# MLA attention rework: first-layer residual parked in DRAM, stacked rotary score operands, gate and weighted sum computed in transposed layout

A Trainium2 kernel in Tile, reviewed for correctness before it was run.

## The reference

~~~python
import jax, jax.numpy as jnp
from jax import lax
import numpy as np
D_MODEL = 2048
BATCH = 1
SEQ = 256
DEPTH = 2
CHUNK = 64
N_MIXERS = 2
N_A = (DEPTH + N_MIXERS - 1) // N_MIXERS
N_B = DEPTH // N_MIXERS
NORM_EPS = 1e-6
SGU_BLOCK = 128
SGU_WIDTH = 2 * D_MODEL
SGU_GROUPS = 16
SGU_GROUP_DIM = SGU_WIDTH // SGU_GROUPS
MLA_HEADS = 16
Q_LORA_RANK = 448
KV_LORA_RANK = 512
QK_NOPE_DIM = 128
QK_ROPE_DIM = 64
V_HEAD_DIM = 128
MLA_WIDTH = MLA_HEADS * V_HEAD_DIM
ROPE_THETA = 10000.0
Q_BLOCK = 128
kernel_name = "hybrid_sgu_mla_adaln_sandwich"
def rms_norm(x, g):
    xf = x.astype(jnp.float32)
    y = xf * lax.rsqrt(jnp.mean(xf * xf, axis=-1, keepdims=True) + NORM_EPS)
    return (y * g.astype(jnp.float32)).astype(x.dtype)
def layer_norm(x, g):
    xf = x.astype(jnp.float32)
    mu = jnp.mean(xf, axis=-1, keepdims=True)
    var = jnp.mean(jnp.square(xf - mu), axis=-1, keepdims=True)
    return ((xf - mu) * lax.rsqrt(var + NORM_EPS) * g.astype(jnp.float32)).astype(x.dtype)
def apply_rope(x, cos, sin):
    xf = x.astype(jnp.float32)
    x1, x2 = jnp.split(xf, 2, axis=-1)
    return jnp.concatenate([x1 * cos - x2 * sin, x1 * sin + x2 * cos], axis=-1).astype(x.dtype)
def sgu_mixer(h, w_in, norm_g, w_s, b_s, w_out):
    B, S, _ = h.shape
    u, v, z = jnp.split(h @ w_in, 3, axis=-1)
    u = jax.nn.gelu(u, approximate=False)
    v = layer_norm(jax.nn.gelu(v, approximate=False), norm_g)
    t_chunk = jnp.arange(SGU_BLOCK) // CHUNK
    mask = (t_chunk[None, :] <= t_chunk[:, None]).astype(w_s.dtype)
    w = w_s * mask[None]
    vb = v.reshape(B, S // SGU_BLOCK, SGU_BLOCK, SGU_GROUPS, SGU_GROUP_DIM)
    vm = jnp.einsum('gts,bnsgc->bntgc', w, vb) + b_s.T[:, :, None]
    y = u * vm.reshape(B, S, SGU_WIDTH) * jax.nn.silu(z)
    return y @ w_out
def chunk_causal_attention(q_nope, q_rope, k_nope, k_rope, v):
    B, S, H, _ = q_nope.shape
    nqb = S // Q_BLOCK
    scale = (QK_NOPE_DIM + QK_ROPE_DIM) ** -0.5
    k_chunk = jnp.arange(S) // CHUNK
    def to_blocks(t):
        return jnp.moveaxis(t.reshape(B, nqb, Q_BLOCK, *t.shape[2:]), 1, 0)
    def one_block(args):
        idx, qn, qr = args
        s = (jnp.einsum('bqhd,bkhd->bhqk', qn, k_nope)
             + jnp.einsum('bqhd,bkd->bhqk', qr, k_rope)).astype(jnp.float32) * scale
        q_chunk = (idx * Q_BLOCK + jnp.arange(Q_BLOCK)) // CHUNK
        mask = k_chunk[None, :] <= q_chunk[:, None]
        p = jax.nn.softmax(jnp.where(mask, s, -1e30), axis=-1).astype(v.dtype)
        return jnp.einsum('bhqk,bkhd->bqhd', p, v)
    out = lax.map(one_block, (jnp.arange(nqb), to_blocks(q_nope), to_blocks(q_rope)))
    return jnp.moveaxis(out, 0, 1).reshape(B, S, H, V_HEAD_DIM)
def mla_mixer(h, w_in, q_norm_g, kv_norm_g, w_uq, w_ukv, w_out):
    B, S, _ = h.shape
    o1 = Q_LORA_RANK
    o2 = o1 + KV_LORA_RANK
    o3 = o2 + QK_ROPE_DIM
    cq, ckv, k_rope, z = jnp.split(h @ w_in, [o1, o2, o3], axis=-1)
    q = (rms_norm(cq, q_norm_g) @ w_uq).reshape(B, S, MLA_HEADS, QK_NOPE_DIM + QK_ROPE_DIM)
    kv = (rms_norm(ckv, kv_norm_g) @ w_ukv).reshape(B, S, MLA_HEADS, QK_NOPE_DIM + V_HEAD_DIM)
    q_nope, q_rope = q[..., :QK_NOPE_DIM], q[..., QK_NOPE_DIM:]
    k_nope, v = kv[..., :QK_NOPE_DIM], kv[..., QK_NOPE_DIM:]
    pos = jnp.arange(S, dtype=jnp.float32)
    inv_freq = ROPE_THETA ** (-jnp.arange(0, QK_ROPE_DIM, 2, dtype=jnp.float32) / QK_ROPE_DIM)
    ang = pos[:, None] * inv_freq[None, :]
    cos, sin = jnp.cos(ang), jnp.sin(ang)
    q_rope = apply_rope(q_rope, cos[:, None, :], sin[:, None, :])
    k_rope = apply_rope(k_rope, cos, sin)
    o = chunk_causal_attention(q_nope, q_rope, k_nope, k_rope, v)
    y = o.reshape(B, S, MLA_WIDTH) * jax.nn.silu(z)
    return y @ w_out
def setup_inputs(seed: int = 0) -> dict:
    key = jax.random.key(seed)
    ks = jax.random.split(key, 17)
    f32 = jnp.float32
    D = D_MODEL
    def nrm(k, shape, s):
        return jax.random.normal(k, shape, f32) * s
    def gain(k, shape):
        return 1.0 + 0.05 * jax.random.normal(k, shape, f32)
    mla_in_cols = Q_LORA_RANK + KV_LORA_RANK + QK_ROPE_DIM + MLA_WIDTH
    return {
        'x': nrm(ks[0], (BATCH, SEQ, D), 1.0),
        'c': nrm(ks[1], (BATCH, D), 1.0),
        'ada_w': nrm(ks[2], (DEPTH, D, 3 * D), 0.5 * D ** -0.5),
        'ada_b': nrm(ks[3], (DEPTH, 3 * D), 0.01),
        'pre_g': gain(ks[4], (DEPTH, D)),
        'post_g': gain(ks[5], (DEPTH, D)),
        'sgu_w_in': nrm(ks[6], (N_A, D, 3 * SGU_WIDTH), D ** -0.5),
        'sgu_norm_g': gain(ks[7], (N_A, SGU_WIDTH)),
        'sgu_w_s': nrm(ks[8], (N_A, SGU_GROUPS, SGU_BLOCK, SGU_BLOCK), SGU_BLOCK ** -0.5),
        'sgu_b_s': gain(ks[9], (N_A, SGU_GROUPS, SGU_BLOCK)),
        'sgu_w_out': nrm(ks[10], (N_A, SGU_WIDTH, D), SGU_WIDTH ** -0.5),
        'mla_w_in': nrm(ks[11], (N_B, D, mla_in_cols), D ** -0.5),
        'mla_q_norm_g': gain(ks[12], (N_B, Q_LORA_RANK)),
        'mla_kv_norm_g': gain(ks[13], (N_B, KV_LORA_RANK)),
        'mla_w_uq': nrm(ks[14], (N_B, Q_LORA_RANK, MLA_HEADS * (QK_NOPE_DIM + QK_ROPE_DIM)), Q_LORA_RANK ** -0.5),
        'mla_w_ukv': nrm(ks[15], (N_B, KV_LORA_RANK, MLA_HEADS * (QK_NOPE_DIM + V_HEAD_DIM)), KV_LORA_RANK ** -0.5),
        'mla_w_out': nrm(ks[16], (N_B, MLA_WIDTH, D), MLA_WIDTH ** -0.5),
    }
def reference(x, c, ada_w, ada_b, pre_g, post_g, sgu_w_in, sgu_norm_g, sgu_w_s, sgu_b_s, sgu_w_out,
              mla_w_in, mla_q_norm_g, mla_kv_norm_g, mla_w_uq, mla_w_ukv, mla_w_out):
    cond = jax.nn.silu(c)
    for i in range(DEPTH):
        mod = cond @ ada_w[i] + ada_b[i]
        shift, scale, gate = jnp.split(mod, 3, axis=-1)
        h = rms_norm(x, pre_g[i]) * (1 + scale[:, None, :]) + shift[:, None, :]
        j = i // N_MIXERS
        if i % N_MIXERS == 0:
            y = sgu_mixer(h, sgu_w_in[j], sgu_norm_g[j], sgu_w_s[j], sgu_b_s[j], sgu_w_out[j])
        else:
            y = mla_mixer(h, mla_w_in[j], mla_q_norm_g[j], mla_kv_norm_g[j], mla_w_uq[j], mla_w_ukv[j], mla_w_out[j])
        x = x + gate[:, None, :] * rms_norm(y, post_g[i])
    return x
_drawn_inputs = setup_inputs
def setup_inputs(seed=0):
    import zlib
    import numpy as np
    out = dict(_drawn_inputs(seed))
    spreads = {}
    factors = {'ada_b': 3.098,
     'sgu_norm_g': 5.971,
     'sgu_b_s': 4.974,
     'mla_q_norm_g': 8.0,
     'mla_kv_norm_g': 3.875}
    for name, (base, spread) in spreads.items():
        noise = np.random.default_rng([zlib.crc32(name.encode()), seed]).standard_normal(out[name].shape)
        drawn = base * np.exp(spread * noise) if base else spread * noise
        out[name] = __import__('jax').numpy.asarray(drawn.astype(out[name].dtype))
    for name, factor in factors.items():
        out[name] = (out[name] * factor).astype(out[name].dtype)
    return out
~~~

## The kernel before

This version passed the check below.

Parts that the change does not touch are left out, as marked.

~~~python
from contextlib import ExitStack
import concourse.bass as bass
import concourse.tile as tile
from concourse import bass_utils, mybir
from concourse._compat import with_exitstack
from concourse.masks import make_identity
F32 = mybir.dt.float32
F32R = mybir.dt.float32r
AF = mybir.ActivationFunctionType
ALU = mybir.AluOpType
AX = mybir.AxisListType
PSUM = bass.MemoryType.PSUM
P = 128
D = 2048
KD = D // P
S = 256
NB = S // P
EPS = 1e-6
CH = 64
NOPE = 128
ROPE = 64
VD = 128
QR = 448
KVR = 512
HK = QR - 3 * P
NEG = -1e30
STEPS = ((0, 2, 0), (2, 2, 24), (4, 2, 45), (6, 2, 78), (8, 4, 115), (12, 4, 162))
AHEAD = 4
XAT = 8
APART = 1
WAT = 12
TAT = 15
NAT = 12
ON_PE = (1, 3, 5, 7, 9, 11)
SPG = 2
LAG2 = 4
MUL = 3
AHEAD0 = 2
RAMP = 15
# ... lines 40 to 42 left out
LAG = 6
LAG1 = 7
PRE = 4
WSLOTS = (0, 2, 4, 6)
PLAN = "e1 e1 e1 e1 T00 T01 s1 F00 F01 H00 L00 H01 e1 e1 L01 T02 T03 g1 c1 F02 H02 c1 g1 g1 L02 s1 c1 c1 g1 c1 F03 c1 g1 H03 g1 L03 T11 s1 T10 F11 F10 H10 L10 g1 s1 b1 H11 b1 L11 T12 F12 H12 L12 s1 T13 b1 F13 H13 b1 b1 b1 L13 b1"
RAW_BUFS = 6
SPLIT_BUFS = 7
SLOTS = 53
class Stream:
    def __init__(self, nc, wp):
# ... lines 53 to 55 left out
        self.ahead = AHEAD
    def split(self, src, h, l):
        self.nc.scalar.copy(out=h, in_=src)
        self.nc.vector.tensor_tensor(out=l, in0=src, in1=h.bitcast(F32), op=ALU.subtract)
    def hook(self, fn):
        self.stages.append((len(self.loads), False, fn))
    def load(self, fn):
        self.loads.append(fn)
    def raw_item(self, name, nk, nn, dmas):
        box = {}
        def load():
            raw = self.wp.tile([P, nk, nn], F32, tag="raw", name=name, bufs=RAW_BUFS)
# ... lines 68 to 72 left out
    def weights(self, name, src, slot=None):
# ... lines 74 to 77 left out
        def stage():
# ... lines 79 to 86 left out
            h = self.wp.tile([P, gk, gn], F32R, tag="wh", name=name + "h", bufs=SPLIT_BUFS)
            l = self.wp.tile([P, gk, gn], F32R, tag="wl", name=name + "l", bufs=SPLIT_BUFS)
# ... lines 89 to 107 left out
    def get(self):
# ... lines 109 to 111 left out
        return self.ready[self.taken - 1]
def spread(main, extra):
    if not main:
        return
# ... lines 116 to 130 left out
):
# ... lines 132 to 136 left out
    const = ctx.enter_context(tc.tile_pool(name="const", bufs=1))
    wp = ctx.enter_context(tc.tile_pool(name="wp", bufs=1))
    sp = ctx.enter_context(tc.tile_pool(name="sp", bufs=1))
    pm = ctx.enter_context(tc.tile_pool(name="pm", bufs=4, space=PSUM))
    pa = ctx.enter_context(tc.tile_pool(name="pa", bufs=4, space=PSUM))
    dp = ctx.enter_context(tc.tile_pool(name="dp", bufs=1, space=bass.MemoryType.DRAM))
    ctx.enter_context(tc.manual_schedule())
    ST = Stream(nc, wp)
    def slot(name, shape=(P, 512), dt=F32):
        return sp.tile(list(shape), dt, tag="s", name=name, bufs=SLOTS)
    def small(name, n):
        return sp.tile([P, n], F32, tag="sm", name=name, bufs=16)
    def acc_bank(name):
        return pm.tile([P, 512], F32, tag="mm", name=name)
    def aux_bank(name):
        return pa.tile([P, 512], F32, tag="ax", name=name)
    def mm(o, l, r, start, stop):
        nc.tensor.matmul(o, lhsT=l, rhs=r, start=start, stop=stop)
    split = ST.split
    def split2(pv, h, l):
        nc.scalar.copy(out=h, in_=pv)
        nc.vector.tensor_tensor(out=l, in0=pv, in1=h.bitcast(F32), op=ALU.subtract)
# ... lines 159 to 162 left out
    ident = const.tile([P, P], F32, name="ident")
# ... lines 164 to 173 left out
    ones = const.tile([P, P], F32, name="ones")
    nc.vector.memset(ones, 1.0)
    eps_t = const.tile([P, 1], F32, name="eps_t")
    nc.vector.memset(eps_t, EPS)
    junk = const.tile([P, 512], mybir.dt.bfloat16, name="junk")
    junk2 = const.tile([P, 512], mybir.dt.bfloat16, name="junk2")
    tab = const.tile([P, NB, 2, ROPE], F32, name="tab")
    maskb = const.tile([P, 384], F32, name="maskb")
# ... lines 182 to 184 left out
    cols = const.tile([P, 2, P], F32, name="cols")
    sc = const.tile([P, KD], F32, name="sc")
# ... lines 187 to 189 left out
    warm = const.tile([P, 1], F32, name="warm")
# ... lines 191 to 202 left out
    shift = const.tile([P, 2, KD], F32, name="shift")
    amul = const.tile([P, 2, KD], F32, name="amul")
    gcol = const.tile([P, 2, KD], F32, name="gcol")
# ... lines 206 to 220 left out
    def diag_of(r, name):
        d = sp.tile([P, P], F32, tag="diag", name=name, bufs=4)
        nc.vector.tensor_scalar_mul(d, ident, r)
        return d
    def ada_items(name, src, width, state):
        nk = 1024 // width
        todo = []
        for k in range(KD):
            def add(k=k):
# ... lines 230 to 234 left out
                def stage(box=state["box"]):
                    if k == 0:
                        state["acc"] = sp.tile([P, 1024], F32, tag="acc", name=f"acc_{name}", bufs=2)[:, 0:width]
# ... lines 238 to 305 left out
    def spread_gate(l):
        ps = aux_bank(f"pg_{l}")
        nc.tensor.transpose(out=ps[0:KD, 0:P], in_=gcol[:, l, :], identity=ident)
        rows = sp.tile([KD, P], F32, tag="grow", name=f"grow_{l}", bufs=1)
        nc.scalar.copy(out=rows, in_=ps[0:KD, 0:P])
        line = dp.tile([1, D], F32, name=f"gline_{l}")
# ... lines 312 to 331 left out
    def run_deferred():
        todo = deferred[:]
        deferred.clear()
        for f in todo:
            f()
    def chain(*fns):
        fns[0]()
        if len(fns) > 1:
            deferred.append(lambda: chain(*fns[1:]))
    def chunk_tasks(name, ks, lhs, evac, per=2):
        ps = [None, None]
        tasks = []
# ... lines 344 to 385 left out
    def hT_steps(k0, nk):
        f = {}
        def mod(k):
# ... lines 389 to 394 left out
            nc.scalar.copy(out=hH[k // 2], in_=f[k])
        def low(k):
            hL[k // 2] = slot(f"hL_{k}", (P, 2, 256), F32R)
            nc.vector.tensor_tensor(out=hL[k // 2], in0=f.pop(k), in1=hH[k // 2].bitcast(F32), op=ALU.subtract)
# ... lines 399 to 409 left out
    dg0 = [None, None]
    def w_chunk(name, w, k0, nk, n, slots=()):
        return [lambda k=k: ST.weights(f"{name}_{k}", w[k * P:min(k + 2, k0 + nk) * P, n * 512:(n + 1) * 512],
                                       slot=slot if k in slots else None)
# ... lines 414 to 456 left out
    def ada_first(box, k):
        raw, w = box["raw"][:, k % 2, :], sc[:, k:k + 1]
        if k not in ON_PE:
            if not acc0:
                acc0.append(sp.tile([P, 1024], F32, tag="acc", name="acc_first", bufs=2)[:, 0:512])
                nc.vector.tensor_scalar_mul(acc0[0], raw, w)
            else:
                nc.vector.scalar_tensor_tensor(acc0[0], raw, w, acc0[0], op0=ALU.mult, op1=ALU.add)
            return
        first = not banks
        if first:
            banks.extend(acc_bank(f"first_{j}") for j in range(4))
        for j in range(4):
            mm(banks[j][:, 0:1], raw[:, j * P:(j + 1) * P], w, first, False)
    def first_split():
        raw = first_raw["raw"]
        h = wp.tile([P, 2, 512], F32R, tag="wh", name="wi_firsth", bufs=SPLIT_BUFS)
        l = wp.tile([P, 2, 512], F32R, tag="wl", name="wi_firstl", bufs=SPLIT_BUFS)
        nc.scalar.copy(out=h, in_=raw)
        ST.ready.append((h, l))
        return lambda i: nc.vector.tensor_tensor(out=l[:, i, :], in0=raw[:, i, :], in1=h[:, i, :].bitcast(F32),
                                                 op=ALU.subtract)
    first_low = []
    for k in range(KD):
        if k == XAT:
            ST.load(load_x)
            ST.hook(square_x)
        if k == NAT:
            ST.hook(norm_x)
            ST.hook(turn_rows)
        if k == WAT:
            n = visits[0][0]
            first_raw = ST.raw_item("wi_first", 2, 512, [
                (lambda r: r, sgu_w_in[0:2 * P, n * 512:(n + 1) * 512].rearrange("(k p) n -> p k n", p=P))])
        if k == TAT:
            ST.hook(lambda: turn_hT(0))
        if k % 2 == 0:
            box = ST.raw_item(
                f"first_{k}", 2, 512,
                [(lambda r, t=t: r.rearrange("p k (t n) -> p k t n", t=2)[:, :, t, :], ada_rows(0, k, 2, t * D, 2 * P))
                 for t in range(2)])
        ST.hook(lambda box=box, k=k: ada_first(box, k))
    def ada_first_sum():
        for j in (0, 2, 1, 3):
            mm(banks[j][:, 0:1], acc0[0][:, j * P:(j + 1) * P], ones[:, 0:1], False, True)
    def before(i):
        ada_put(0, i, 1, banks[i][:, 0:1], banks[2 + i][:, 0:1])
        if i == 1:
            first_low[0](1)
    ST.hook(ada_first_sum)
    ST.stages.append((len(ST.loads), True, lambda: first_low.append(first_split())))
    ST.hook(lambda: first_low[0](0))
    ST.hook(lambda: mod_hT(0, before))
    todo = []
    si = 1
    ada1 = [f for k0 in range(0, KD, 4) for f in ada_range(1, k0, 4)]
    for n, k0, nk, at in visits:
        while si < len(STEPS) and at >= STEPS[si][2]:
            items = ada_range(0, STEPS[si][0], STEPS[si][1])
            if si == 1:
                for i, (b, q) in enumerate([(b, q) for q in range(1, 4) for b in range(NB)]):
                    items[i] = lambda f=items[i], b=b, q=q: (f(), ST.hook(lambda: scale_x(b, q)))
            apart = [lambda: None] * APART
            spread(todo, items[:-1] + apart + items[-1:] + apart + hT_steps(STEPS[si][0], STEPS[si][1]))
            todo = []
            si += 1
        todo += w_chunk(f"wi_{n}_{k0}", sgu_w_in, k0, nk, n) if at else []
    extra = ada_gate(0) + ada1
    spread(todo, extra[:E1])
    spread([f for n in range(16, 24) for f in w_chunk(f"wi_{n}", sgu_w_in, 0, KD, n)], extra[E1:E1 + E2])
    xr = [[None] * 4 for _ in range(NB)]
    def load_xr(b, q):
        xr[b][q] = slot(f"xr_{b}_{q}")
        nc.sync.dma_start(out=xr[b][q], in_=x[b * P:(b + 1) * P, q * 512:(q + 1) * 512])
    spread([f for n in range(4) for f in w_chunk(f"wo_{n}", sgu_w_out, 0, 32, n)],
            extra[E1 + E2:] + [lambda b=b, q=q: ST.load(lambda: load_xr(b, q)) for b in range(NB) for q in range(4)])
    gate1 = ada_gate(1)
    spread(w_chunk("wm_0", mla_w_in, 0, KD, 0, WSLOTS), [])
    spread([f for n in range(1, 5) for f in w_chunk(f"wm_{n}", mla_w_in, 0, KD, n)], gate1[:G1])
    QK = NOPE + ROPE
    def uq_items(q4):
        c0, cw = q4 * 4 * QK, 4 * QK
        return [lambda k=k: ST.weights(f"uq_{q4}_{k}", mla_w_uq[k * P:min(k * P + P, QR), c0:c0 + cw])
                for k in range(4)]
    def ukv_items(hp):
        return w_chunk(f"ukv_{hp}", mla_w_ukv, 0, 4, hp)
    z3 = w_chunk("wm_5", mla_w_in, 0, KD, 5)
    o0 = w_chunk("wp_0", mla_w_out, 0, KD, 0)
    o1 = w_chunk("wp_1", mla_w_out, 0, KD, 1)
    def fills(z, a, b):
        f = {p: z[2 * p:2 * p + 2] for p in range(4)}
        f.update({4: a[0:2], 5: a[2:4], 6: a[4:6] + b[0:1], 7: b[1:4]})
        return f, [a[6], b[4], a[7]] + b[5:]
    fill, rest_o = fills(z3, o0, o1)
    spread(uq_items(0) + ukv_items(0), [])
    for p in range(8):
        todo = []
        if p + 1 < 8:
            if p % 2 == 1:
                todo += uq_items((p + 1) // 2)
            todo += ukv_items(p + 1)
        todo += fill[p]
        spread(todo, [])
    spread(rest_o[:3], [])
    spread(rest_o[3:] + w_chunk("wp_2", mla_w_out, 0, KD, 2), gate1[G1:])
    spread(w_chunk("wp_3", mla_w_out, 0, KD, 3), [])
    lhs0 = pair_lhs(hH, hL)
    part = {}
    def ev_first(n):
        def evac(b, ps):
            def f():
                part[n, b] = slot(f"part_{n}_{b}")
                nc.scalar.copy(out=part[n, b], in_=ps)
            deferred.append(f)
        return evac
    def ev_add(n, then=None):
        def evac(b, ps):
            def f():
                nc.vector.tensor_tensor(out=part[n, b], in0=ps, in1=part[n, b], op=ALU.add)
                if then:
                    then(n, b)
            deferred.append(f)
        return evac
    stats = [const.tile([P, 8, 6], F32, name=f"stats_{b}") for b in range(NB)]
# ... lines 581 to 586 left out
    def v_stats(n, b):
        j = n - 8
        nc.vector.bn_stats(out=stats[b][:, j, :], in_=part[n, b])
        if j == 7 and b == NB - 1:
# ... lines 591 to 593 left out
            for b in range(NB):
                rv[b] = const.tile([P, 1], F32, name=f"rv_{b}")
                nc.scalar.activation(rv[b], mvs[b][:, 1:2], AF.Sqrt, bias=eps_t, scale=1.0)
            for b in range(NB):
                nc.vector.reciprocal(out=rv[b], in_=rv[b])
                mu[b] = const.tile([P, 1], F32, name=f"mu_{b}")
                nc.vector.scalar_tensor_tensor(mu[b], mvs[b][:, 0:1], -1.0, rv[b], op0=ALU.mult, op1=ALU.mult)
    def visit(n, k0, nk):
        last = k0 + nk == KD
        ev = ev_first(n) if k0 == 0 else ev_add(n, None if not last else on_u if n < 8 else on_v)
        return chunk_tasks(f"pi_{n}_{k0}", range(k0, k0 + nk), lhs0, ev)
    n_last = max(i for i, v in enumerate(visits) if v[0] >= 8)
# ... lines 606 to 611 left out
    def spatial_load(q):
        wsn = slot(f"wsn_{q}", (P, 4, P))
        nc.gpsimd.dma_start(out=wsn, in_=sgu_w_s[4 * q:4 * q + 4].rearrange("g t s -> t g s"))
        nc.gpsimd.memset(wsn[0:CH, :, CH:P], 0.0)
        return wsn
    def spatial(q, wsn):
        ps = aux_bank(f"wst_{q}")
        for i in range(4):
            nc.tensor.transpose(out=ps[:, i * P:(i + 1) * P], in_=wsn[:, i, :], identity=ident)
        wsH[q] = slot(f"wsH_{q}", (P, 4, P), F32R)
        wsL[q] = slot(f"wsL_{q}", (P, 4, P), F32R)
        split2(ps.rearrange("p (g t) -> p g t", t=P), wsH[q], wsL[q])
    g_bc = {}
    def load_g(j):
        g_bc[j] = sp.tile([P, 512], F32, tag="gbc", name=f"gbc_{j}", bufs=1)
        nc.gpsimd.dma_start(out=g_bc[j], in_=sgu_norm_g[:, j * 512:(j + 1) * 512].broadcast_to([P, 512]))
    def mix_prep(j, b):
        v = part.pop((8 + j, b))
        def gain():
            nc.vector.tensor_tensor(out=v, in0=v, in1=g_bc[j], op=ALU.mult)
        def high():
            vH0[b] = slot(f"vh_{j}_{b}", (P, 512), F32R)
            nc.scalar.copy(out=vH0[b], in_=v)
        def low():
            vL0[b] = slot(f"vl_{j}_{b}", (P, 512), F32R)
            nc.vector.tensor_tensor(out=vL0[b], in0=v, in1=vH0[b].bitcast(F32), op=ALU.subtract)
        chain(lambda: nc.scalar.activation(v, v, AF.Identity, bias=mu[b], scale=rv[b]), gain, high, low)
    def mix(j):
        for b in range(NB):
            ps = aux_bank(f"mix_{j}_{b}")
            u = part[j, b]
            for i in range(2):
                g = 2 * j + i
                cs = slice(i * 256, (i + 1) * 256)
                a, al = wsH[g // 4][:, g % 4, :], wsL[g // 4][:, g % 4, :]
                mm(ps[:, cs], a, vH0[b][:, cs], True, False)
                mm(ps[:, cs], al, vH0[b][:, cs], False, False)
                mm(ps[:, cs], a, vL0[b][:, cs], False, True)
# ... lines 650 to 750 left out
    def ready1(b, gate):
        r, ss1 = [], small(f"ss1_{b}", 4)
        def norm():
            r.append(y_rstd(0, b, gate))
        def add(q):
            y = yg[0][b][q]
            nc.vector.scalar_tensor_tensor(y, y, r[0], xr[b][q], op0=ALU.mult, op1=ALU.add)
            nc.scalar.activation(junk, y, AF.Square, accum_out=ss1[:, q:q + 1])
        def turn():
            t = small(f"ss1t_{b}", 1)
            nc.vector.reduce_sum(out=t, in_=ss1, axis=AX.X)
# ... lines 762 to 769 left out
    for n in range(4):
# ... lines 771 to 778 left out
        if n == 3:
            ST.ahead = PRE
        run(t[16 - LAG - 1:], LAG if n == 3 else 0)
    hH1 = [[None] * 4 for _ in range(NB)]
    hL1 = [[None] * 4 for _ in range(NB)]
    hp1 = [[None] * 4 for _ in range(NB)]
    def turn_h1(b, q):
        ps = hp1[b][q] = [aux_bank(f"h1_{b}_{q}_{i}") for i in range(2)]
        for i in range(4):
            mm(ps[i // 2][:, (i % 2) * P:(i % 2 + 1) * P], x1[b][q][:, i * P:(i + 1) * P], dg1[b], True, True)
    def mod_h1(b, q):
        ps = hp1[b][q]
        fs = [slot(f"h1f_{b}_{q}_{i}", (P, 2, P)) for i in range(2)]
        for i in range(4):
            k = 4 * q + i
            f, p = fs[i // 2][:, i % 2, :], ps[i // 2][:, (i % 2) * P:(i % 2 + 1) * P]
            if i < 2:
                nc.scalar.activation(f, p, AF.Identity,
                                     bias=shift[:, 1, k:k + 1], scale=amul[:, 1, k:k + 1])
            else:
                nc.vector.tensor_scalar(out=f, in0=p, scalar1=amul[:, 1, k:k + 1],
                                        scalar2=shift[:, 1, k:k + 1], op0=ALU.mult, op1=ALU.add)
        hp1[b][q] = fs
    def high_h1(b, q):
        hH1[b][q] = slot(f"h1H_{b}_{q}", (P, 4, P), F32R)
        for i, f in enumerate(hp1[b][q]):
            nc.scalar.copy(out=hH1[b][q][:, 2 * i:2 * i + 2, :], in_=f)
    def low_h1(b, q):
        hL1[b][q] = slot(f"h1L_{b}_{q}", (P, 4, P), F32R)
        for i, f in enumerate(hp1[b][q]):
            ks = slice(2 * i, 2 * i + 2)
            nc.vector.tensor_tensor(out=hL1[b][q][:, ks, :], in0=f, in1=hH1[b][q][:, ks, :].bitcast(F32),
                                    op=ALU.subtract)
    lhs1 = quad_lhs(hH1, hL1)
    nc.gpsimd.dma_start(out=tab, in_=rope_tab.rearrange("(b p) t r -> p b t r", p=P))
    lat = [[None, None] for _ in range(NB)]
    def ev_lat(n):
        def evac(b, ps):
            def f():
                lat[b][n] = slot(f"lat_{b}_{n}")
                nc.scalar.copy(out=lat[b][n], in_=ps)
            deferred.append(f)
        return evac
# ... lines 822 to 842 left out
    for w in PLAN.split():
        if w[0] in "THFL":
            acts[w[0]](int(w[1]), int(w[2]))
        else:
            dict(g=go, b=back, s=stage, c=tail, e=lambda n: flush(len(lagging) - n))[w[0]](int(w[1:] or 1))
    run_deferred()
    ST.ahead = AHEAD
    run(t[LAG1:])
    run(chunk_tasks("pm_1", range(KD), lhs1, ev_lat(1)))
    def rope(dst, src, b, nh, name):
        cosb = tab[:, b, 0:1, :].broadcast_to([P, nh, ROPE])
        sinb = tab[:, b, 1:2, :].broadcast_to([P, nh, ROPE])
        t = slot(name + "t", (P, nh, ROPE))
        hf = ROPE // 2
        nc.vector.tensor_tensor(out=t[:, :, 0:hf], in0=src[:, :, hf:ROPE], in1=sinb[:, :, 0:hf], op=ALU.mult)
        nc.vector.tensor_tensor(out=t[:, :, hf:ROPE], in0=src[:, :, 0:hf], in1=sinb[:, :, hf:ROPE], op=ALU.mult)
        nc.vector.tensor_tensor(out=dst, in0=src, in1=cosb, op=ALU.mult)
        nc.vector.tensor_tensor(out=dst, in0=dst, in1=t, op=ALU.add)
    qn, kvn, krd = [], [], []
    def norm_latent(b):
        l0, l1 = lat[b]
        rq = rstd_of(sumsq([l0[:, 0:QR]], f"ssq_{b}"), QR, f"rq_{b}")
        rk = rstd_of(sumsq([l0[:, QR:512], l1[:, 0:QR]], f"ssk_{b}"), KVR, f"rk_{b}")
        t = slot(f"qn_{b}")
        nc.scalar.mul(t[:, 0:QR], l0[:, 0:QR], rq)
        nc.scalar.mul(t[:, QR:512], l0[:, 384:QR], rq)
        qn.append(t)
        t = slot(f"kvn_{b}")
        nc.scalar.mul(t[:, 0:512 - QR], l0[:, QR:512], rk)
        nc.scalar.mul(t[:, 512 - QR:512], l1[:, 0:QR], rk)
        kvn.append(t)
        t = slot(f"krd_{b}", (P, 4, ROPE))
        nc.gpsimd.memset(t, 0.0)
        rope(t[:, 0:1, :], l1[:, QR:512].rearrange("p (h r) -> p h r", r=ROPE), b, 1, f"krt_{b}")
        nc.vector.tensor_copy(out=t[:, 3, :], in_=t[:, 0, :])
        krd.append(t)
    cqH, cqL, ckH, ckL = [], [], [], []
    def turn_latent(src, gcol, name, k, H, L, stacked=None):
        ps = aux_bank(f"{name}p_{k}")
        h = slot(f"{name}h_{k}", (P, 2, 256), F32R)
        l = slot(f"{name}l_{k}", (P, 2, 256), F32R)
        H.append(h)
        L.append(l)
        def turn():
            for i in range(2):
                for b in range(NB):
                    nc.tensor.transpose(out=ps[:, i * 256 + b * P:i * 256 + (b + 1) * P],
                                        in_=src[b][:, (k + i) * P:(k + i + 1) * P], identity=ident)
        def high():
            for i in range(2):
                nc.scalar.mul(h[:, i, :], ps[:, i * 256:(i + 1) * 256], gcol(k + i))
        def low():
            for i in range(2):
                r = slice(HK if k + i == stacked else 0, P)
                o = h if k + i == stacked else l
                nc.vector.scalar_tensor_tensor(o[r, i, :], ps[r, i * 256:(i + 1) * 256], gcol(k + i)[r, :],
                                               h[r, i, :].bitcast(F32), op0=ALU.mult, op1=ALU.subtract)
        chain(turn, high, low)
    krH = slot("krH", (P, 2, 256), F32R)
    krL = slot("krL", (P, 2, 256), F32R)
    def turn_kr():
        pkr = aux_bank("pkr")
        for i in range(2):
            for b in range(NB):
                nc.tensor.transpose(out=pkr[:, i * 256 + b * P:i * 256 + (b + 1) * P],
                                    in_=krd[b][:, 2 * i:2 * i + 2, :].rearrange("p h r -> p (h r)"), identity=ident)
        chain(lambda: nc.scalar.copy(out=krH, in_=pkr.rearrange("p (h t) -> p h t", t=256)),
              lambda: nc.vector.tensor_tensor(out=krL, in0=pkr.rearrange("p (h t) -> p h t", t=256),
                                              in1=krH.bitcast(F32), op=ALU.subtract))
    sz = [[None] * 4 for _ in range(NB)]
    def ev_sz(n):
        def evac(b, ps):
            def f():
                sz[b][n] = slot(f"sz_{b}_{n}")
                nc.scalar.activation(sz[b][n], ps, AF.Silu)
            deferred.append(f)
        return evac
    t = chunk_tasks("pm_2", range(KD), lhs1, ev_sz(0))
# ... lines 921 to 938 left out
    flush()
    scale = (NOPE + ROPE) ** -0.5
    yH1, yL1 = [None] * 8, [None] * 8
    qst, kst = {}, {}
    def tick():
        ST.tick(SPLIT_BUFS - 1)
# ... lines 945 to 948 left out
        return got
    def q_unit(q4):
        gs = take(4)
        parts = []
        for k in range(4):
            h, l = (g[:, 0, :] for g in gs[k])
            xh, xl = cqH[k // 2][:, k % 2, :], cqL[k // 2][:, k % 2, :]
            parts += [(xh, h), (xl, h), (xh, l)] if k < 3 else [(xh, h), (xh, l)]
        last = len(parts) - 1
        ps = acc_bank(f"qr_{q4}")
        for b in range(NB):
            bs = slice(b * P, (b + 1) * P)
            o = ps[:, b * 256:(b + 1) * 256]
            for i, (xv, w) in enumerate(parts):
                mm(o, xv[:, bs], w.rearrange("p (h r) -> p h r", r=QK)[:, :, NOPE:QK], i == 0, i == last)
        qr = slot(f"qr_{q4}", (P, NB, 4, ROPE))
        qv = ps.rearrange("p (b h r) -> p b h r", b=NB, r=ROPE)
        for b in range(NB):
            rope(qr[:, b], qv[:, b], b, 4, f"qrt_{q4}_{b}")
        qH, qL = [], []
        for p in range(2):
            ps = acc_bank(f"qn_{q4}_{p}")
            for i in range(2):
                o = ps[:, i * 256:(i + 1) * 256]
                cs = slice((2 * p + i) * QK, (2 * p + i) * QK + NOPE)
                for j, (xv, w) in enumerate(parts):
                    mm(o, w[:, cs], xv, j == 0, j == last)
            h = slot(f"qH_{q4}_{p}", (P, 2, 256), F32R)
            l = slot(f"qL_{q4}_{p}", (P, 2, 256), F32R)
            split2(ps.rearrange("p (h t) -> p h t", t=256), h, l)
            qH.append(h)
            qL.append(l)
        def turn():
            pt = aux_bank(f"qrT_{q4}")
            for p in range(2):
                for b in range(NB):
                    nc.tensor.transpose(out=pt[:, p * 256 + b * P:p * 256 + (b + 1) * P],
                                        in_=qr[:, b, 2 * p:2 * p + 2, :].rearrange("p h r -> p (h r)"),
                                        identity=ident)
            rH = slot(f"qrH_{q4}", (P, 2, 256), F32R)
            rL = slot(f"qrL_{q4}", (P, 2, 256), F32R)
            split2(pt.rearrange("p (h t) -> p h t", t=256), rH, rL)
            for p in range(2):
                qst[2 * q4 + p] = (qH[p], qL[p], rH[:, p, :], rL[:, p, :])
        return turn
    def kv_unit(hp, between=None):
        gs = take(2)
        ps = acc_bank(f"k_{hp}")
        for i in range(2):
            o = ps[:, i * 256:(i + 1) * 256]
            cs = slice(i * 256, i * 256 + NOPE)
            for k in range(4):
                wh, wl = gs[k // 2]
                xh, xl = ckH[k // 2][:, k % 2, :], ckL[k // 2][:, k % 2, :]
                mm(o, wh[:, k % 2, cs], xh, k == 0, False)
                mm(o, wh[:, k % 2, cs], xl, False, False)
                mm(o, wl[:, k % 2, cs], xh, False, k == 3)
        kH = slot(f"kH_{hp}", (P, 2, 256), F32R)
        kL = slot(f"kL_{hp}", (P, 2, 256), F32R)
        split2(ps.rearrange("p (h t) -> p h t", t=256), kH, kL)
        if between:
            between()
        tick()
        ps = acc_bank(f"v_{hp}")
        for b in range(NB):
            o = ps[:, b * 256:(b + 1) * 256]
            bs = slice(b * P, (b + 1) * P)
            for k in range(4):
                wh, wl = gs[k // 2]
                xh, xl = ckH[k // 2][:, k % 2, bs], ckL[k // 2][:, k % 2, bs]
                hv = wh[:, k % 2, :].rearrange("p (h r) -> p h r", r=256)[:, :, NOPE:256]
                lv = wl[:, k % 2, :].rearrange("p (h r) -> p h r", r=256)[:, :, NOPE:256]
                mm(o, xh, hv, k == 0, False)
                mm(o, xh, lv, False, False)
                mm(o, xl, hv, False, k == 3)
        vH = slot(f"vH_{hp}", (P, NB, 256), F32R)
        vL = slot(f"vL_{hp}", (P, NB, 256), F32R)
        split2(ps.rearrange("p (b t) -> p b t", t=256), vH, vL)
        kst[hp] = (kH, kL, vH, vL)
    att = {}
    def scores(hp):
        qH, qL, rH, rL = qst[hp]
        kH, kL = kst[hp][0:2]
        prob, rinv = [], []
        banks = []
        for b in range(NB):
            nkey = (b + 1) * P
            ps = acc_bank(f"s_{hp}_{b}")
            bs = slice(b * P, (b + 1) * P)
            for i in range(2):
                o = ps[:, i * nkey:(i + 1) * nkey]
                ks = slice(0, nkey)
                mm(o, qH[:, i, bs], kH[:, i, ks], True, False)
                mm(o, qH[:, i, bs], kL[:, i, ks], False, False)
                mm(o, qL[:, i, bs], kH[:, i, ks], False, False)
                mm(o, rH[:, bs], krH[:, i, ks], False, False)
                mm(o, rH[:, bs], krL[:, i, ks], False, False)
                mm(o, rL[:, bs], krH[:, i, ks], False, True)
            banks.append(ps)
        for b in range(NB):
            nkey = (b + 1) * P
            ps = banks[b]
            sm = slot(f"sm_{hp}_{b}", (P, 2, nkey))
            mx = small(f"mx_{hp}_{b}", 2)
            su = small(f"su_{hp}_{b}", 2)
            mb = maskb[:, 0:P] if b == 0 else maskb[:, P:3 * P]
            for i in range(2):
                nc.vector.tensor_tensor_reduce(
                    out=sm[:, i, :], in0=ps[:, i * nkey:(i + 1) * nkey], in1=mb, scale=1.0, scalar=-3e38,
                    op0=ALU.add, op1=ALU.max, accum_out=mx[:, i:i + 1])
            nm = small(f"nm_{hp}_{b}", 2)
            nc.vector.tensor_scalar_mul(nm, mx, -scale)
            for i in range(2):
                nc.scalar.activation(sm[:, i, :], sm[:, i, :], AF.Exp, bias=nm[:, i:i + 1], scale=scale,
                                     accum_out=su[:, i:i + 1])
            prob.append(sm)
            rinv.append(su)
        att[hp] = [prob, rinv]
    def turn_p(hp):
        prob = att[hp][0]
        ph = []
        for i in range(2):
            pt = aux_bank(f"pT_{hp}_{i}")
            nc.tensor.transpose(out=pt[:, 0:P], in_=prob[0][:, i, :], identity=ident)
            nc.tensor.transpose(out=pt[:, P:2 * P], in_=prob[1][:, i, 0:P], identity=ident)
            nc.tensor.transpose(out=pt[:, 2 * P:3 * P], in_=prob[1][:, i, P:2 * P], identity=ident)
            pH = slot(f"pH_{hp}_{i}", (P, 384), F32R)
            pL = slot(f"pL_{hp}_{i}", (P, 384), F32R)
            split2(pt[:, 0:384], pH, pL)
            ph.append((pH, pL))
        att[hp].append(ph)
    def weigh(hp):
        prob, su, ph = att[hp]
        vH, vL = kst[hp][2:4]
        po = aux_bank(f"o_{hp}")
        for i in range(2):
            pH, pL = ph[i]
            vs = slice(i * VD, (i + 1) * VD)
            for b in range(NB):
                o = po[:, b * 256 + i * VD:b * 256 + (i + 1) * VD]
                for kb in range(b + 1):
                    pc = slice((b + kb) * P, (b + kb + 1) * P)
                    mm(o, pH[:, pc], vH[:, kb, vs], kb == 0, False)
                    mm(o, pH[:, pc], vL[:, kb, vs], False, False)
                    mm(o, pL[:, pc], vH[:, kb, vs], False, kb == b)
        y = slot(f"y1_{hp}", (P, NB, 256))
        for b in range(NB):
            ri = small(f"ri_{hp}_{b}", 2)
            nc.vector.reciprocal(out=ri, in_=su[b])
            for i in range(2):
                h = 2 * hp + i
                nc.vector.scalar_tensor_tensor(
                    y[:, b, i * VD:(i + 1) * VD], po[:, b * 256 + i * VD:b * 256 + (i + 1) * VD], ri[:, i:i + 1],
                    sz[b][h // 4][:, (h % 4) * VD:(h % 4 + 1) * VD], op0=ALU.mult, op1=ALU.mult)
        att[hp] = y
    def turn_o(hp):
        y = att.pop(hp)
        pt = aux_bank(f"y1T_{hp}")
        for i in range(2):
            for b in range(NB):
                nc.tensor.transpose(out=pt[:, i * 256 + b * P:i * 256 + (b + 1) * P],
                                    in_=y[:, b, i * VD:(i + 1) * VD], identity=ident)
        yH1[hp] = slot(f"y1H_{hp}", (P, 2, 256), F32R)
        yL1[hp] = slot(f"y1L_{hp}", (P, 2, 256), F32R)
        split2(pt.rearrange("p (h t) -> p h t", t=256), yH1[hp], yL1[hp])
    def finish(b, gate):
        r = y_rstd(1, b, gate)
        for i, (q, c0, n) in enumerate([(0, 0, 128), (0, 128, 384), (1, 0, 512), (2, 0, 512), (3, 0, 512)]):
            cs = slice(c0, c0 + n)
            y = yg[1][b][q][:, cs]
            nc.vector.scalar_tensor_tensor(y, y, r, x1[b][q][:, cs], op0=ALU.mult, op1=ALU.add)
            nc.sync.dma_start(out=out[b * P:(b + 1) * P, q * 512 + c0:q * 512 + c0 + n], in_=y)
    lhs_o = pair_lhs(yH1, yL1)
    z_t = chunk_tasks("pm_5", range(KD), lhs1, ev_sz(3))
    o_t = chunk_tasks("pp_0", range(KD), lhs_o, ev_out(1, 0, finish))
    o1_t = chunk_tasks("pp_1", range(KD), lhs_o, ev_out(1, 1, finish))
    fill, rest_o = fills(z_t, o_t, o1_t)
    ST.ahead = 0
    for _ in range(6):
        tick()
    turn = q_unit(0)
    kv_unit(0, turn)
    tick()
    scores(0)
    tick()
    for p in range(8):
        turn = None
        if p + 1 < 8:
            if (p + 1) % 2 == 0:
                turn = q_unit((p + 1) // 2)
            kv_unit(p + 1, turn)
            tick()
        turn_p(p)
        tick()
        run(fill[p][0:1])
        weigh(p)
        tick()
        if p + 1 < 8:
            scores(p + 1)
        tick()
        run(fill[p][1:2] if p == 7 else fill[p][1:])
        tick()
        turn_o(p)
        tick()
        if p == 7:
            run(fill[p][2:])
    ST.ahead = AHEAD
    run(rest_o)
    t = chunk_tasks("pp_2", range(KD), lhs_o, ev_out(1, 2, finish))
    run(t[:-SPG])
    spread_gate(1)
    run(t[-SPG:])
# ... lines 1161 to 1164 left out
    for b, q in unscaled:
        nc.vector.tensor_tensor(out=yg[1][b][q], in0=yg[1][b][q], in1=gates[1][q], op=ALU.mult)
    run(t[-MUL:], LAG2)
    flush()
    run_deferred()
_INS = ["x", "c", "ada_w", "ada_b", "pre_g", "post_g", "sgu_w_in", "sgu_norm_g", "sgu_w_s", "sgu_b_s", "sgu_w_out",
        "mla_w_in", "mla_q_norm_g", "mla_kv_norm_g", "mla_w_uq", "mla_w_ukv", "mla_w_out"]
_OUTS = [((1, S, D), "float32")]
def _rope_table():
    import numpy as np
    f = np.float32
    inv = f(10000.0) ** (-np.arange(0, ROPE, 2, dtype=f) / f(ROPE))
    ang = np.arange(S, dtype=f)[:, None] * inv[None, :]
    co, si = np.cos(ang), np.sin(ang)
    return np.ascontiguousarray(
        np.stack([np.concatenate([co, co], 1), np.concatenate([-si, si], 1)], 1).astype(f))
def kernel(**inputs):
# ... lines 1182 to 1185 left out
    from concourse.bass_utils import run_bass_kernel_spmd as _run
    nc = _bacc.Bacc("TRN2", target_bir_lowering=False, num_devices=1)
    arrays, args = {}, []
    for name in _INS:
        a = _np.ascontiguousarray(inputs[name])
        arrays[f"in_{name}_dram"] = a
        args.append(nc.dram_tensor(f"in_{name}_dram", a.shape, _mybir.dt.from_np(a.dtype), kind="ExternalInput").ap())
    tabs = _rope_table()
    arrays["in_rope_dram"] = tabs
    args.append(nc.dram_tensor("in_rope_dram", tabs.shape, _mybir.dt.from_np(tabs.dtype), kind="ExternalInput").ap())
    for i, (shape, dtype) in enumerate(_OUTS):
        dt = _mybir.dt.from_np(_np.dtype(dtype))
        args.append(nc.dram_tensor(f"out_{i}_dram", shape, dt, kind="ExternalOutput").ap())
# ... lines 1199 to 1204 left out
~~~

## The change

The change frees eight SBUF slots during attention by writing the first layer's result to DRAM tiles and fetching it back before the final residual add. It duplicates the rotary halves across partitions, so one operand carries high and low parts together and each score needs two rotary matmuls instead of three. The attention output is produced already transposed, with values stationary and probabilities moving. The softmax reciprocal and SiLU gate are folded together, transposed beforehand and applied in one multiply.

~~~diff
--- before.py
+++ after.py
@@ -539,17 +539,25 @@
         return [lambda k=k: ST.weights(f"uq_{q4}_{k}", mla_w_uq[k * P:min(k * P + P, QR), c0:c0 + cw])
                 for k in range(4)]
     def ukv_items(hp):
         return w_chunk(f"ukv_{hp}", mla_w_ukv, 0, 4, hp)
+    aside = [[dp.tile([P, 512], F32, name=f"aside_{b}_{q}") for q in range(4)] for b in range(NB)]
+    x1r = [[None] * 4 for _ in range(NB)]
+    def put_aside(b, q):
+        nc.sync.dma_start(out=aside[b][q], in_=yg[0][b][q])
+    def fetch(b, q):
+        x1r[b][q] = slot(f"x1r_{b}_{q}")
+        nc.sync.dma_start(out=x1r[b][q], in_=aside[b][q])
     z3 = w_chunk("wm_5", mla_w_in, 0, KD, 5)
     o0 = w_chunk("wp_0", mla_w_out, 0, KD, 0)
     o1 = w_chunk("wp_1", mla_w_out, 0, KD, 1)
     def fills(z, a, b):
         f = {p: z[2 * p:2 * p + 2] for p in range(4)}
         f.update({4: a[0:2], 5: a[2:4], 6: a[4:6] + b[0:1], 7: b[1:4]})
         return f, [a[6], b[4], a[7]] + b[5:]
     fill, rest_o = fills(z3, o0, o1)
-    spread(uq_items(0) + ukv_items(0), [])
+    spread(uq_items(0) + ukv_items(0),
+           [lambda b=b, q=q: ST.hook(lambda: put_aside(b, q)) for b in range(NB) for q in range(4)])
     for p in range(8):
         todo = []
         if p + 1 < 8:
             if p % 2 == 1:
@@ -558,9 +566,10 @@
         todo += fill[p]
         spread(todo, [])
     spread(rest_o[:3], [])
     spread(rest_o[3:] + w_chunk("wp_2", mla_w_out, 0, KD, 2), gate1[G1:])
-    spread(w_chunk("wp_3", mla_w_out, 0, KD, 3), [])
+    spread(w_chunk("wp_3", mla_w_out, 0, KD, 3),
+           [lambda b=b, q=q: ST.load(lambda: fetch(b, q)) for b in range(NB) for q in range(4)])
     lhs0 = pair_lhs(hH, hL)
     part = {}
     def ev_first(n):
         def evac(b, ps):
@@ -855,10 +864,13 @@
         t = slot(name + "t", (P, nh, ROPE))
         hf = ROPE // 2
         nc.vector.tensor_tensor(out=t[:, :, 0:hf], in0=src[:, :, hf:ROPE], in1=sinb[:, :, 0:hf], op=ALU.mult)
         nc.vector.tensor_tensor(out=t[:, :, hf:ROPE], in0=src[:, :, 0:hf], in1=sinb[:, :, hf:ROPE], op=ALU.mult)
-        nc.vector.tensor_tensor(out=dst, in0=src, in1=cosb, op=ALU.mult)
-        nc.vector.tensor_tensor(out=dst, in0=dst, in1=t, op=ALU.add)
+        u = slot(name + "u", (P, nh, ROPE))
+        nc.vector.tensor_tensor(out=u, in0=src, in1=cosb, op=ALU.mult)
+        both = [P, nh, 2, ROPE]
+        nc.vector.tensor_tensor(out=dst, in0=u.unsqueeze(2).broadcast_to(both), in1=t.unsqueeze(2).broadcast_to(both),
+                                op=ALU.add)
     qn, kvn, krd = [], [], []
     def norm_latent(b):
         l0, l1 = lat[b]
         rq = rstd_of(sumsq([l0[:, 0:QR]], f"ssq_{b}"), QR, f"rq_{b}")
@@ -870,12 +882,10 @@
         t = slot(f"kvn_{b}")
         nc.scalar.mul(t[:, 0:512 - QR], l0[:, QR:512], rk)
         nc.scalar.mul(t[:, 512 - QR:512], l1[:, 0:QR], rk)
         kvn.append(t)
-        t = slot(f"krd_{b}", (P, 4, ROPE))
-        nc.gpsimd.memset(t, 0.0)
-        rope(t[:, 0:1, :], l1[:, QR:512].rearrange("p (h r) -> p h r", r=ROPE), b, 1, f"krt_{b}")
-        nc.vector.tensor_copy(out=t[:, 3, :], in_=t[:, 0, :])
+        t = slot(f"krd_{b}", (P, 1, 2, ROPE))
+        rope(t, l1[:, QR:512].rearrange("p (h r) -> p h r", r=ROPE), b, 1, f"krt_{b}")
         krd.append(t)
     cqH, cqL, ckH, ckL = [], [], [], []
     def turn_latent(src, gcol, name, k, H, L, stacked=None):
         ps = aux_bank(f"{name}p_{k}")
@@ -897,19 +907,18 @@
                 o = h if k + i == stacked else l
                 nc.vector.scalar_tensor_tensor(o[r, i, :], ps[r, i * 256:(i + 1) * 256], gcol(k + i)[r, :],
                                                h[r, i, :].bitcast(F32), op0=ALU.mult, op1=ALU.subtract)
         chain(turn, high, low)
-    krH = slot("krH", (P, 2, 256), F32R)
-    krL = slot("krL", (P, 2, 256), F32R)
+    krH = slot("krH", (P, 256), F32R)
+    krL = slot("krL", (P, 256), F32R)
     def turn_kr():
         pkr = aux_bank("pkr")
-        for i in range(2):
-            for b in range(NB):
-                nc.tensor.transpose(out=pkr[:, i * 256 + b * P:i * 256 + (b + 1) * P],
-                                    in_=krd[b][:, 2 * i:2 * i + 2, :].rearrange("p h r -> p (h r)"), identity=ident)
-        chain(lambda: nc.scalar.copy(out=krH, in_=pkr.rearrange("p (h t) -> p h t", t=256)),
-              lambda: nc.vector.tensor_tensor(out=krL, in0=pkr.rearrange("p (h t) -> p h t", t=256),
-                                              in1=krH.bitcast(F32), op=ALU.subtract))
+        for b in range(NB):
+            nc.tensor.transpose(out=pkr[:, b * P:(b + 1) * P], in_=krd[b].rearrange("p h d r -> p (h d r)"), identity=ident)
+        nc.gpsimd.memset(krL[ROPE:P].bitcast(F32), 0.0)
+        chain(lambda: nc.scalar.copy(out=krH, in_=pkr[:, 0:256]),
+              lambda: nc.vector.tensor_tensor(out=krL[0:ROPE], in0=pkr[0:ROPE, 0:256], in1=krH[0:ROPE].bitcast(F32),
+                                              op=ALU.subtract))
     sz = [[None] * 4 for _ in range(NB)]
     def ev_sz(n):
         def evac(b, ps):
             def f():
@@ -954,18 +963,18 @@
             h, l = (g[:, 0, :] for g in gs[k])
             xh, xl = cqH[k // 2][:, k % 2, :], cqL[k // 2][:, k % 2, :]
             parts += [(xh, h), (xl, h), (xh, l)] if k < 3 else [(xh, h), (xh, l)]
         last = len(parts) - 1
-        ps = acc_bank(f"qr_{q4}")
+        ps = aux_bank(f"qr_{q4}")
         for b in range(NB):
             bs = slice(b * P, (b + 1) * P)
             o = ps[:, b * 256:(b + 1) * 256]
             for i, (xv, w) in enumerate(parts):
                 mm(o, xv[:, bs], w.rearrange("p (h r) -> p h r", r=QK)[:, :, NOPE:QK], i == 0, i == last)
-        qr = slot(f"qr_{q4}", (P, NB, 4, ROPE))
+        qr = [slot(f"qr_{q4}_{b}", (P, 4, 2, ROPE)) for b in range(NB)]
         qv = ps.rearrange("p (b h r) -> p b h r", b=NB, r=ROPE)
         for b in range(NB):
-            rope(qr[:, b], qv[:, b], b, 4, f"qrt_{q4}_{b}")
+            rope(qr[b], qv[:, b], b, 4, f"qrt_{q4}_{b}")
         qH, qL = [], []
         for p in range(2):
             ps = acc_bank(f"qn_{q4}_{p}")
             for i in range(2):
@@ -978,19 +987,20 @@
             split2(ps.rearrange("p (h t) -> p h t", t=256), h, l)
             qH.append(h)
             qL.append(l)
         def turn():
-            pt = aux_bank(f"qrT_{q4}")
             for p in range(2):
-                for b in range(NB):
-                    nc.tensor.transpose(out=pt[:, p * 256 + b * P:p * 256 + (b + 1) * P],
-                                        in_=qr[:, b, 2 * p:2 * p + 2, :].rearrange("p h r -> p (h r)"),
-                                        identity=ident)
-            rH = slot(f"qrH_{q4}", (P, 2, 256), F32R)
-            rL = slot(f"qrL_{q4}", (P, 2, 256), F32R)
-            split2(pt.rearrange("p (h t) -> p h t", t=256), rH, rL)
-            for p in range(2):
-                qst[2 * q4 + p] = (qH[p], qL[p], rH[:, p, :], rL[:, p, :])
+                pt = aux_bank(f"qrT_{q4}_{p}")
+                for i in range(2):
+                    for b in range(NB):
+                        nc.tensor.transpose(out=pt[:, i * 256 + b * P:i * 256 + (b + 1) * P],
+                                            in_=qr[b][:, 2 * p + i].rearrange("p d r -> p (d r)"),
+                                            identity=ident)
+                r = slot(f"qrS_{q4}_{p}", (P, 2, 256), F32R)
+                pv = pt.rearrange("p (h t) -> p h t", t=256)
+                nc.scalar.copy(out=r, in_=pv)
+                nc.vector.tensor_tensor(out=r[ROPE:P], in0=pv[ROPE:P], in1=r[ROPE:P].bitcast(F32), op=ALU.subtract)
+                qst[2 * q4 + p] = (qH[p], qL[p], r)
         return turn
     def kv_unit(hp, between=None):
         gs = take(2)
         ps = acc_bank(f"k_{hp}")
@@ -1026,9 +1036,9 @@
         split2(ps.rearrange("p (b t) -> p b t", t=256), vH, vL)
         kst[hp] = (kH, kL, vH, vL)
     att = {}
     def scores(hp):
-        qH, qL, rH, rL = qst[hp]
+        qH, qL, rS = qst[hp]
         kH, kL = kst[hp][0:2]
         prob, rinv = [], []
         banks = []
         for b in range(NB):
@@ -1040,11 +1050,10 @@
                 ks = slice(0, nkey)
                 mm(o, qH[:, i, bs], kH[:, i, ks], True, False)
                 mm(o, qH[:, i, bs], kL[:, i, ks], False, False)
                 mm(o, qL[:, i, bs], kH[:, i, ks], False, False)
-                mm(o, rH[:, bs], krH[:, i, ks], False, False)
-                mm(o, rH[:, bs], krL[:, i, ks], False, False)
-                mm(o, rL[:, bs], krH[:, i, ks], False, True)
+                mm(o, rS[:, i, bs], krH[:, ks], False, False)
+                mm(o, rS[:, i, bs], krL[:, ks], False, True)
             banks.append(ps)
         for b in range(NB):
             nkey = (b + 1) * P
             ps = banks[b]
@@ -1076,48 +1085,57 @@
             pL = slot(f"pL_{hp}_{i}", (P, 384), F32R)
             split2(pt[:, 0:384], pH, pL)
             ph.append((pH, pL))
         att[hp].append(ph)
-    def weigh(hp):
-        prob, su, ph = att[hp]
-        vH, vL = kst[hp][2:4]
-        po = aux_bank(f"o_{hp}")
-        for i in range(2):
-            pH, pL = ph[i]
-            vs = slice(i * VD, (i + 1) * VD)
-            for b in range(NB):
-                o = po[:, b * 256 + i * VD:b * 256 + (i + 1) * VD]
-                for kb in range(b + 1):
-                    pc = slice((b + kb) * P, (b + kb + 1) * P)
-                    mm(o, pH[:, pc], vH[:, kb, vs], kb == 0, False)
-                    mm(o, pH[:, pc], vL[:, kb, vs], False, False)
-                    mm(o, pL[:, pc], vH[:, kb, vs], False, kb == b)
-        y = slot(f"y1_{hp}", (P, NB, 256))
+    def gate_rows(hp):
+        su = att[hp][1]
+        zr = slot(f"zr_{hp}", (P, NB, 256))
         for b in range(NB):
             ri = small(f"ri_{hp}_{b}", 2)
             nc.vector.reciprocal(out=ri, in_=su[b])
             for i in range(2):
                 h = 2 * hp + i
-                nc.vector.scalar_tensor_tensor(
-                    y[:, b, i * VD:(i + 1) * VD], po[:, b * 256 + i * VD:b * 256 + (i + 1) * VD], ri[:, i:i + 1],
-                    sz[b][h // 4][:, (h % 4) * VD:(h % 4 + 1) * VD], op0=ALU.mult, op1=ALU.mult)
-        att[hp] = y
-    def turn_o(hp):
-        y = att.pop(hp)
-        pt = aux_bank(f"y1T_{hp}")
+                nc.vector.tensor_scalar_mul(zr[:, b, i * VD:(i + 1) * VD],
+                                            sz[b][h // 4][:, (h % 4) * VD:(h % 4 + 1) * VD], ri[:, i:i + 1])
+        att[hp].append(zr)
+    def turn_gate(hp):
+        zr = att[hp][2]
+        pt = aux_bank(f"zT_{hp}")
         for i in range(2):
             for b in range(NB):
                 nc.tensor.transpose(out=pt[:, i * 256 + b * P:i * 256 + (b + 1) * P],
-                                    in_=y[:, b, i * VD:(i + 1) * VD], identity=ident)
+                                    in_=zr[:, b, i * VD:(i + 1) * VD], identity=ident)
+        zt = slot(f"zt_{hp}")
+        nc.scalar.copy(out=zt, in_=pt)
+        att[hp].append(zt)
+    def weigh(hp):
+        prob, su, zr, ph, zt = att[hp]
+        vH, vL = kst[hp][2:4]
+        po = aux_bank(f"o_{hp}")
+        for low in range(2):
+            for i in range(2):
+                pv = ph[i][low]
+                vs = slice(i * VD, (i + 1) * VD)
+                for kb in range(NB):
+                    o = po[:, i * 256 + kb * P:(i + 1) * 256]
+                    pc = slice(0, 256) if kb == 0 else slice(256, 384)
+                    mm(o, vH[:, kb, vs], pv[:, pc], low + i + kb == 0, low + i + kb == 3)
+                    if not low:
+                        mm(o, vL[:, kb, vs], pv[:, pc], False, False)
+        y = slot(f"y1_{hp}")
+        nc.vector.tensor_tensor(out=y, in0=po, in1=zt, op=ALU.mult)
+        att[hp] = y
+    def split_o(hp):
+        y = att.pop(hp).rearrange("p (h t) -> p h t", t=256)
         yH1[hp] = slot(f"y1H_{hp}", (P, 2, 256), F32R)
         yL1[hp] = slot(f"y1L_{hp}", (P, 2, 256), F32R)
-        split2(pt.rearrange("p (h t) -> p h t", t=256), yH1[hp], yL1[hp])
+        split2(y, yH1[hp], yL1[hp])
     def finish(b, gate):
         r = y_rstd(1, b, gate)
         for i, (q, c0, n) in enumerate([(0, 0, 128), (0, 128, 384), (1, 0, 512), (2, 0, 512), (3, 0, 512)]):
             cs = slice(c0, c0 + n)
             y = yg[1][b][q][:, cs]
-            nc.vector.scalar_tensor_tensor(y, y, r, x1[b][q][:, cs], op0=ALU.mult, op1=ALU.add)
+            nc.vector.scalar_tensor_tensor(y, y, r, x1r[b][q][:, cs], op0=ALU.mult, op1=ALU.add)
             nc.sync.dma_start(out=out[b * P:(b + 1) * P, q * 512 + c0:q * 512 + c0 + n], in_=y)
     lhs_o = pair_lhs(yH1, yL1)
     z_t = chunk_tasks("pm_5", range(KD), lhs1, ev_sz(3))
     o_t = chunk_tasks("pp_0", range(KD), lhs_o, ev_out(1, 0, finish))
@@ -1135,11 +1153,12 @@
         turn = None
         if p + 1 < 8:
             if (p + 1) % 2 == 0:
                 turn = q_unit((p + 1) // 2)
-            kv_unit(p + 1, turn)
+            kv_unit(p + 1, turn or (lambda: gate_rows(0)) if p == 0 else turn)
             tick()
         turn_p(p)
+        turn_gate(p)
         tick()
         run(fill[p][0:1])
         weigh(p)
         tick()
@@ -1147,9 +1166,11 @@
             scores(p + 1)
         tick()
         run(fill[p][1:2] if p == 7 else fill[p][1:])
         tick()
-        turn_o(p)
+        split_o(p)
+        if p + 1 < 8:
+            gate_rows(p + 1)
         tick()
         if p == 7:
             run(fill[p][2:])
     ST.ahead = AHEAD
~~~

## The check

The check is the build for the chip, then a run in the instruction-level simulator with its race detector on. The run must end, and the outputs must be finite and agree with the reference within bounds. The ways it can end:

A. it passes
B. a data race: two accesses to the same memory (SBUF, PSUM or DRAM) that nothing orders, a PSUM bank conflict among them
C. a semaphore race: a wait that different increments can meet, or an increment or clear that is not ordered with a wait and can change what the wait sees
D. deadlock or hang: instructions wait on each other for ever, whether the build finds the cycle, the simulator stops, or the run times out
E. NaN or inf turns up in an output or on the way
F. wrong values: finite, but they differ from the reference by more than the check allows
G. a read of memory that was never written or still holds another tile's data, or an access out of bounds
H. the build refuses the kernel: no space, an operand or instruction that the hardware rules do not allow, or a check of the builder such as low-precision accumulation
I. the chip stops the program with an error

## The review, before the run

**Residual through DRAM.** `put_aside` reads `yg[0][b][q]`, which `ready1` turns in place into the residual. Its hooks follow all `wm_4` stages, and at most seven splits are held ahead, so they are emitted long after `ready1` and the `T` steps of `PLAN`. The `aside` tiles have distinct names in a `bufs=1` pool, as the existing `stats_{b}` list does, and they do not share a buffer. Tile orders store before fetch through the DRAM tile.

The last `fetch` may sit after the last `wp_3` load. It is issued only if the stream looks ahead by loads, and that code is not shown. If it were skipped, `x1r[1][3]` would be None and the build would stop.

**Slots (53).**
- Entering p=0 after `scores(0)`: h1 16, `sz` 6, latents and kr 10, remaining q 3, v 2, `sm` 2, total 39. `kv_unit(1)` adds four and `zr` one, giving 44; `turn_p` and `turn_gate` reach about 47. The old version also held eight residual slots.
- `pm_5` frees four h1 slots per trip while outputs add two, so later trips shrink.
- The extra `u` and second `qr` slots fit.
- At the fetch: 16 outputs, at most eight `yg[1]`, eight `x1r` and the gates. No cycle.

**PSUM banks.** Every new aux bank (`qr`, two `qrT`, `zT`, `o`) is evacuated in the same call, so four suffice. `scores` needs two acc banks beside two held by a fill chunk, as before.

**Written bits in `weigh`.** Only low=i=kb=0 has start set. By the Trainium skill's PSUM page, a start clears the bits of the whole bank in the quadrants written. With M=128 that is the full bank, so the first write to columns 256:512 overwrites. The kb=1 write to 128:256 adds onto set bits. The only stop is the final matmul, at low+i+kb==3. All 512 columns are written before the multiply.

**Layouts.** `pT` columns 0:256 are key block 0 against all queries, and 256:384 are key block 1 against query block 1. The `pc` and `o` slices match. `zt` has the same head-then-token order as `po`, and `split_o` gives the old `yH1` layout.

**List order in `att`.** `gate_rows(0)` runs inside `kv_unit(1)` because the conditional parses as `(turn or lambda) if p == 0 else turn`. Later ones run at the end of the previous trip, after `scores(p + 1)`. The order is prob, su, zr, ph, zt, matching the unpack. `sz[b][3]` is complete before `gate_rows(6)`.

**Rotary algebra.** `r` holds high in rows 0:64 and low in 64:128. `krH` holds high twice; `krL` holds low then zero. The two matmuls give hh + lh and hl, the same three terms. All `krL` rows are written: Vector writes 0:64 and GpSimd zeroes 64:128. The in-place subtraction on `r[ROPE:P]` is elementwise on identical addresses, and its other input is PSUM.

**Access patterns.** The doubled add has three free dimensions (4, 2 with step 0, 64). By the skill's DVE scalar-operand page, tensor_tensor takes three 3-D patterns; with the partition count carried separately, it fits. Rotation signs are unchanged.

**Numerics.** Normalising in the gate before an fp32 transpose only reorders multiplications. The omitted low-by-low terms were omitted before.

**Least trusted.** `nc.gpsimd.memset(krL[ROPE:P].bitcast(F32), 0.0)` writes an F32R matmul operand through an F32 view. Every other visible F32R operand is written as F32R. A builder rule demanding F32R-rounded producers would refuse it. Zero is exact in either format, so values cannot suffer, and no rule shown forbids it.

A 0.72, B 0.03, C 0.01, D 0.04, E 0.01, F 0.04, G 0.03, H 0.11, I 0.01

Forecast: A

## The result

The version passed the check. It also gave the right result on a Trainium2 chip.

## Which parts matter

Each of these was run through the same check:

- the change without its part at lines 562 to 877 (from `spread(w_chunk("wp_3", mla_w_out, 0, KD, 3), [])`) of the kernel before: was refused by the build ("ValueError: Input dims and shape must have the same length. input_dims = [["p"], ["h"], ["d"], ["r"]], input_shape = [128, 4, 64] /   line 1219, in kernel: tile_trunk(tc, *args) /   line 943, in tile_trunk: turn_kr()")
- the change without its part at lines 901 to 967 (from `krH = slot("krH", (P, 2, 256), F32R)`) of the kernel before: was refused by the build ("IndexError: slice (Some(0), Some(2), None) for dimension 1 is out of range [0, 1] for [128, 1, 2, 64] /   line 1222, in kernel: tile_trunk(tc, *args) /   line 946, in tile_trunk: turn_kr()")

## Why

The passing check and the correct chip run show that the accesses are ordered and the values are close enough. The mechanisms below are read from the code. None of the slips described was run.

**One start flag per bank in `weigh`.** The old loop finished each output block, low terms included, before opening the next, so it could set start at every `kb == 0`. The new loop has `for low in range(2)` outermost, so both heads' sums in `po` stay open across the `low` passes.
- The line `mm(o, vH[:, kb, vs], pv[:, pc], low + i + kb == 0, low + i + kb == 3)` sets start once.
- By the rule the review cites, a start clears the written bits of the whole bank in the quadrants written.
- That clear lets the first write to columns 256:512 overwrite. The `kb == 1` writes to 128:256 and 384:512 then add to columns already written.
- Keeping the old `kb == 0` start inside the high pass would have cleared head 0's bits when head 1 began. The later low-part matmul would then have replaced head 0's high sum. Not run.

**The stacked rotary operands.** The rotary score matmuls contract over all 128 rows.
- `r` holds the query's high part in rows 0:64 and its low part in rows 64:128.
- `krH` holds the key's high part twice. `krL` holds the low part, then zeros.
- The two products give the same three terms as before: high by high, low by high, and high by low.
- `krL` is complete only because of `nc.gpsimd.memset(krL[ROPE:P].bitcast(F32), 0.0)`, since the Vector subtraction writes `krL[0:ROPE]` alone. Without the memset the matmul would read 64 rows never written as this tile. Not run.
- The low half of `r` needs the second copy of the rotary values, which the doubled add in `rope` supplies.

**The order of entries in `att`.** `turn_gate` reads `att[hp][2]`, and `weigh` unpacks five entries.
- `gate_rows(0)` runs inside `kv_unit(1, ...)`, after `scores(0)` and before `turn_p(0)`.
- Each later `gate_rows(p + 1)` comes late in trip p, after `scores(p + 1)` and before the next trip's `turn_p`.
- Calling it after `turn_p` would have put the probabilities at index 2.

**The parked residual.** `put_aside` stores `yg[0][b][q]`, and `fetch` loads the same `aside[b][q]`. Dependency tracking on that DRAM tile orders the two transfers, and `finish` reads the new tile `x1r[b][q]`. A missing `fetch` would have left None in the list and failed while the kernel was traced. The pass therefore shows that all eight fetches were issued before their use.

**What the part-out runs decide.** Both were refused in `turn_kr()`.
- With the old key tile, the new `rearrange` met "input_shape = [128, 4, 64]".
- With the old `turn_kr` and the new tile, the slice was "out of range [0, 1] for [128, 1, 2, 64]".
- They show that the key layout and its transpose must change together. They stop before simulation and test no ordering, slot count or arithmetic.

**Not settled.** The exact peak use of the 53 slots is unknown, since parts of the stream and output code are left out. The margin of the numerical agreement is not printed. The gain in time is not shown.

## On a chip

A simulator pass alone leaves open how finely the chip keeps PSUM written-bits: the Trainium skill's PSUM page says trn2 behaves as one bit per 32-partition quadrant and column. The code shows every matmul into `po` writing all 128 partitions, so the sharing of a bit within a quadrant makes no difference there, and the reported Trainium2 run gave the right result.

## The review in hindsight

The forecast was right. The deciding step was the written-bits paragraph: "Only low=i=kb=0 has start set", followed by the check that the first write to columns 256:512 overwrites and the `kb=1` write to 128:256 adds. It stopped short of saying why a single start had become necessary: putting `low` outermost keeps two heads' sums open in one bank.

The `att` order and the rotary terms were also worked through from the lines themselves.

Two doubts were closed by the run. The feared refusal of the `krL` memset did not happen, so the builder accepts that F32 view as the code uses it. The worry about the last `fetch` was correctly tied to a visible failure, a None at build, and that failure did not occur.

The slot count of "about 47" rests partly on lines left out. The pass shows there is no deadlock, not that the figure is exact.

## What to carry to other kernels

When a loop over accumulation terms is moved outside a loop over output blocks in one PSUM bank, recheck the start flags, because a start clears the bits of the whole bank in the quadrants written. When an operand is stacked to fill the contraction rows, list the product of every row block and confirm that each block is written, zeros included. A change of tile layout must reach its producer and its consumer together: in both part-out runs here the build refused the kernel at the shape mismatch.
